# A change to a kernel

A Trainium2 kernel in Tile. Each change is traced through the code before it is run; then its result is given, and at the end why.

## The inputs

From the reference program:

~~~python
D_MODEL = 2048
BATCH = 1
SEQ = 256
DEPTH = 1
ATT_HEADS = 16
ATT_KV_HEADS = 2
HEAD_DIM = 64
ATT_WIDTH = ATT_HEADS * HEAD_DIM
KV_WIDTH = ATT_KV_HEADS * HEAD_DIM
GROUP = ATT_HEADS // ATT_KV_HEADS
WINDOW = 128
BLOCK = 128
ROT_DIM = HEAD_DIM // 4
ROPE_THETA = 500000.0
HG_HEADS = 8
HG_EXPAND = 128
HG_HEAD_V = 128
HG_F_WIDTH = HG_HEADS * HG_EXPAND
HG_V_WIDTH = HG_HEADS * HG_HEAD_V
CHUNK = 64
N_LB = DEPTH + 1
FFN_HIDDEN = ((8 * D_MODEL // 3 + 255) // 256) * 256
N_MOD = 6
IN_COLS = ATT_WIDTH + 2 * KV_WIDTH + 2 * HG_F_WIDTH + 2 * HG_V_WIDTH + 2 * D_MODEL
EPS = 1e-6
PLE_DIM = 256
ATT_HEAD_DIM = 64
ATT_WIDTH_2 = D_MODEL // 2
ATT_HEADS_2 = ATT_WIDTH_2 // ATT_HEAD_DIM
BAND_CHUNKS = 9
MAX_REL_DIST = 256
GLA_HEADS = 4
GLA_WIDTH = D_MODEL // 2
GLA_DV = GLA_WIDTH // GLA_HEADS
GLA_KEY_WIDTH = GLA_WIDTH // 2
GLA_DK = GLA_KEY_WIDTH // GLA_HEADS
GLA_GATE_RANK = 16
GLA_GATE_TAU = 16.0
MIX_WIDTH = ATT_WIDTH_2 + GLA_WIDTH
D_FF = 5632
CONV_WIDTH = 3
def setup_inputs(seed=0):
    out = dict(first_inputs(seed))
    for name, value in second_inputs(seed + 1).items():
        if name != "x":
            out[name + "_2"] = value
    return out
def setup_inputs(seed=0):
    import zlib
    import numpy as np
    out = dict(_drawn_inputs(seed))
    spreads = {}
    factors = {'attn_sinks': 2.68,
     'hg_lower_bounds': 3.502,
     'gla_norm_w_2': 3.563,
     'b_ffn_conv_2': 4.668,
     'norm_ple_w_2': 27.221,
     'att_rel_bias_2': 3.854}
    for name, (base, spread) in spreads.items():
        noise = np.random.default_rng([zlib.crc32(name.encode()), seed]).standard_normal(out[name].shape)
        drawn = base * np.exp(spread * noise) if base else spread * noise
        out[name] = __import__('jax').numpy.asarray(drawn.astype(out[name].dtype))
    for name, factor in factors.items():
        out[name] = (out[name] * factor).astype(out[name].dtype)
    return out
~~~

## The kernel

This version passes the check below. Parts that the changes do not touch are left out, as marked.

~~~python
from contextlib import ExitStack
import numpy as np
import concourse.bass as bass
import concourse.tile as tile
from concourse import mybir
F32 = mybir.dt.float32
F32R = mybir.dt.float32r
I32 = mybir.dt.int32
U8 = mybir.dt.uint8
AF = mybir.ActivationFunctionType
ALU = mybir.AluOpType
AX = mybir.AxisListType
PSUM = bass.MemoryType.PSUM
D = 2048
T = 256
# ... lines 16 to 22 stand in the diff
def _ffn(name, w_up, w_down):
    out = []
    for pi, (t0, nt) in enumerate(PARTS):
        for i in range(nt // 2):
            c = 128 * (t0 + 2 * i)
            out.append((f"{name}u{t0 // 2 + i}", w_up, _r(c, 256) + _r(FF + c, 256), _r(0, KD), "A"))
        for j in range(4):
            out.append((f"{name}d{pi}_{j}", w_down, _r(512 * j, 512), _r(t0, nt), "A"))
    return out
def _groups():
    g = []
    al = _r(0, KD)
    def w1(name, c, n, form="A"):
        g.append((name, "w_in", _r(c, n), al, form))
    w1("st", 2304, 1024, "S")
    g[-1][2].extend(_r(3328, 1024))
    w1("q0", 0, 512)
    w1("q1", 512, 512)
    w1("kv", 1024, 256)
    w1("qh0", 1280, 512, "C")
    w1("qh1", 1792, 512, "C")
    for j in range(4):
        w1(f"ga{j}", 5376 + 512 * j, 512, "C")
        g.append((f"ya{j}", "w_attn_proj", _r(512 * j, 512), _r(0, 8), "C"))
    w1("g0", 4352, 512, "C")
    w1("g1", 4864, 512, "C")
    for j in range(4):
        w1(f"gh{j}", 7424 + 512 * j, 512, "C")
        g.append((f"yh{j}", "w_hgrn_proj", _r(512 * j, 512), _r(0, 8), "C"))
    for j in range(4):
        g.append((f"o{j}", "w_out", _r(512 * j, 512), al, "A"))
    for j in range(4):
        g.append((f"pp{j}", "w_ple_proj_2", _r(512 * j, 512), _r(0, 2), "C"))
    g += _ffn("f", "w_ffn_in", "w_ffn_out")
    def w2(name, c, n, form="A"):
        g.append((name, "w_in_2", _r(c, n), al, form))
    w2("kg", 3584, 512)
    w2("qg", 3072, 512)
    w2("lr", 6144, 128)
    w2("vg0", 4096, 512, "B")
    w2("vg1", 4608, 512, "B")
    for j in range(2):
        w2(f"ka{j}", 1024 + 512 * j, 512)
        w2(f"qa{j}", 512 * j, 512)
        w2(f"va{j}", 2048 + 512 * j, 512, "B")
    w2("rg0", 5120, 512)
    w2("rg1", 5632, 512)
    for j in range(4):
        g.append((f"p{j}", "w_out_2", _r(512 * j, 512), _r(0, 4) + _r(8, 8) + _r(4, 4), "A"))
    g += _ffn("s", "w_ffn_up_2", "w_ffn_down_2")
    for j in range(4):
        g.append((f"pg{j}", "w_ple_gate_2", _r(512 * j, 512), al, "A"))
# ... lines 75 to 77 left out
    for gi, (name, w, cols, kts, form) in enumerate(_groups()):
# ... lines 79 to 87 left out
def _pack_weights(inputs):
# ... lines 89 to 91 left out
    for i, (gi, kts, rng, _, _) in enumerate(hus):
        name, w, cols, _, _ = groups[gi]
        cols = cols[rng[0]:rng[1]]
# ... lines 95 to 107 left out
        for j, kt in enumerate(kts):
# ... lines 109 to 122 left out
NV = _o
LEVELS = (1, 2, 4, 8, 16, 32)
def _consts():
# ... lines 126 to 128 left out
    ones = np.ones((128, 128), np.float32)
# ... lines 130 to 147 left out
    cf = np.concatenate([ident, ones, rot, swap, band, small], axis=1)
# ... lines 149 to 157 left out
    cu = np.concatenate([x.astype(np.int32) for x in masks], axis=1)
    return cf, cu
NCF = 128 * 4 + 256 + 8
NCU = 128 * 6 + 256 + 256
def _pack(inputs):
    a = {k: np.asarray(v) for k, v in inputs.items()}
    vec = np.empty((128, NV), np.float32)
    for n, c in _VECS:
        v = a[n].reshape(-1, 128)
        vec[:, _VOFF[n]:_VOFF[n] + c] = v.T
    ada = np.ascontiguousarray(a["w_ada"][0].T).reshape(96, 128, 2048)
    xT = np.ascontiguousarray(a["x"][0].T.reshape(KD, 128, T).transpose(1, 0, 2))
    pT = np.ascontiguousarray(a["p_2"][0, 0].T.reshape(2, 128, T).transpose(1, 0, 2))
    cf, cu = _consts()
    return {
        "x": xT, "p": pT, "c": a["c"].reshape(1, D), "pos": a["positions"].reshape(1, T),
        "ada": ada, "w": _pack_weights(a), "vec": vec,
        "sink": a["attn_sinks"].reshape(1, 16), "bias": a["att_rel_bias_2"][0],
        "gup": a["w_gla_gate_up_2"][0], "cf": cf, "cu": cu,
    }
_SHAPES = {
    "x": (128, KD, T), "p": (128, 2, T), "c": (1, D), "pos": (1, T), "ada": (96, 128, 2048),
    "w": (len(_half_units()) // 2, 128, 2048), "vec": (128, NV), "sink": (1, 16),
    "bias": (16, 513), "gup": (16, 512), "cf": (128, NCF), "cu": (128, NCU),
}
class Tiles:
    def __init__(self, model, name, width, dt=F32):
        self.model, self.name, self.width, self.dt = model, name, width, dt
        self.per = 1024 // width
        self.slots = {}
    def __getitem__(self, kt):
        i = kt // self.per
        if i not in self.slots:
            self.slots[i] = self.model.slot(self.name, self.dt).rearrange("p (k c) -> p k c", c=self.width)
        return self.slots[i][:, kt % self.per, :]
class Model:
    def __init__(self, ctx, tc, ins, out, dbg=None):
# ... lines 195 to 203 stand in the diff
        self.pst = pool("pst", 6, space=PSUM)
        self.pmi = pool("pmi", 2, space=PSUM)
        self.n = 0
        self.bgq = []
# ... lines 208 to 211 left out
    def nm(self, s):
        self.n += 1
        return f"{s}_{self.n}"
    def t(self, tag="t", shape=(128, 256), dt=F32, **k):
        return self.tp.tile(list(shape), dt, tag=tag, name=self.nm(tag), **k)
    def m(self, tag, shape, dt=F32, bufs=1):
        return self.mp.tile(list(shape), dt, tag=tag, name=self.nm(tag), bufs=bufs)
    def slot(self, name, dt=F32):
        return self.s4.tile([128, 1024], dt, tag="s4", name=self.nm(name))
    def f32s(self, name):
        return Tiles(self, name, 256)
    def hls(self, name):
        return Tiles(self, name, 512, F32R)
    def misc(self):
        return self.pmi.tile([128, 512], F32, tag="mi", name=self.nm("mi"))
    def act(self, out, in_, func=AF.Copy, **k):
        self.nc.scalar.activation(out=out, in_=in_, func=func, **k)
    def tt(self, out, a, b, op):
        self.nc.vector.tensor_tensor(out=out, in0=a, in1=b, op=op)
    def add(self, out, a, b):
        self.tt(out, a, b, ALU.add)
    def mul(self, out, a, b):
        self.tt(out, a, b, ALU.mult)
# ... lines 235 to 243 left out
    def mm(self, out, lhsT, rhs, start=True, stop=True):
        self.nc.tensor.matmul(out, lhsT, rhs, start=start, stop=stop, skip_group_check=True)
    def vcol(self, name, i):
        o = _VOFF[name] + i
        return self.vec[:, o:o + 1]
    def vcols(self, name, i, n):
        o = _VOFF[name] + i
        return self.vec[:, o:o + n]
    def split(self, dst, kt, src):
        d = dst[kt]
        self.act(d[:, 0:256], src)
        self.sub(d[:, 256:512], src, d[:, 0:256].bitcast(F32))
    def lin(self, ps, out=None):
# ... lines 257 to 259 left out
            out = self.t()
        self.add(out, ps[:, 0:256], lo)
        return out
    def rstd_from(self, ps, dim, out):
# ... lines 264 to 295 stand in the diff
        self.cu = self.cst.tile([128, NCU], U8, name="cu")
        self.ST = [self.cst.tile([128, 256], F32, name=f"ST{i}") for i in range(2)]
        self.scr = self.dram.tile([4, 128, 1024], F32, name="scr")
    def setup_late(self):
        nc, ins = self.nc, self.ins
        for i in range(2):
            cu = self.slot("cu", I32)[:, 0:NCU // 2]
            nc.sync.dma_start(cu, ins["cu"][:, NCU // 2 * i:NCU // 2 * (i + 1)])
            nc.vector.tensor_copy(self.cu[:, NCU // 2 * i:NCU // 2 * (i + 1)], cu)
        self.sink = self.cst.tile([128, 16], F32, name="sink")
        nc.sync.dma_start(self.sink, ins["sink"].to_broadcast([128, 16]))
        for s in self.ST:
            nc.vector.memset(s, 0.0)
    def x(self, kt):
        return self.xt[kt]
    def plan(self):
        self.groups, self.hus = _groups(), _half_units()
        self.gidx = {g[0]: i for i, g in enumerate(self.groups)}
        gstart = {}
        for i, h in enumerate(self.hus):
            if h[2]:
                gstart[self.groups[h[0]][0]] = i
        at = {}
        def spread(units, a, b):
            for n, u in enumerate(units):
                i = a + (b - a) * n // len(units)
                at.setdefault(i, []).append(u)
        for kt in range(KD):
            at[2 * kt] = [kt, 16 + kt]
        nb = gstart["pp0"] - 8
        spread(_r(32, 48), gstart["q0"], nb)
        spread(_r(80, 16), gstart["fu0"], gstart["fu7"])
        self.seq = []
        for i in range(len(self.hus)):
            for u in at.get(i, []):
                self.seq.append(("a", u))
            self.seq.append(("h", i))
        self.loads = []
        for kind, i in self.seq:
            if kind == "a":
                self.loads.append((kind, i))
            elif i % 2 == 0:
                self.loads.append((kind, i // 2))
        self.lp = self.ld_done = self.sp = 0
        self.raw, self.conv = {}, {}
        self.cv_done = 0
        self.hd = {}
    def load_ahead(self, n=3):
        while self.lp < len(self.loads) and self.lp < self.ld_done + n:
            kind, i = self.loads[self.lp]
            r = self.rawp.tile([128, 2048], F32, tag="raw", name=self.nm("raw"))
            self.nc.sync.dma_start(r, self.ins["ada" if kind == "a" else "w"][i])
            self.raw[(kind, i)] = r
            self.lp += 1
    def do_ada(self, u):
        r = self.raw.pop(("a", u))
        acc = self.m("adac", (128, 1), bufs=4)
        ttr = self.nc.vector.tensor_tensor_reduce
        ttr(r[:, 0:1024], r[:, 0:1024], self.crow[0], 1.0, self.vcol("b_ada", u), ALU.mult, ALU.add, acc)
        ttr(r[:, 1024:2048], r[:, 1024:2048], self.crow[1], 1.0, acc, ALU.mult, ALU.add, self.mod[:, u:u + 1])
        self.ld_done += 1
    def do_conv(self, i):
        r = self.raw[("h", i // 2)][:, 1024 * (i % 2):1024 * (i % 2) + 1024]
        hi = self.cv.tile([128, 1024], F32R, tag="hi", name=self.nm("hi"))
        lo = self.cv.tile([128, 1024], F32R, tag="lo", name=self.nm("lo"))
        self.act(hi, r)
        self.sub(lo, r, hi.bitcast(F32))
        self.conv[i] = (hi, lo)
        if i % 2:
            self.raw.pop(("h", i // 2))
            self.ld_done += 1
    def convert_to(self, i):
        while self.cv_done <= min(i, len(self.hus) - 1) and self.sp < len(self.seq):
            kind, k = self.seq[self.sp]
            self.load_ahead()
            if kind == "a":
                self.do_ada(k)
            else:
                self.do_conv(k)
                self.cv_done = k + 1
            self.sp += 1
            self.load_ahead()
    def do_mm(self, i):
        gi, kts, rng, first, last = self.hus[i]
        name, _, cols, allk, form = self.groups[gi]
        nc_ = rng[1] - rng[0]
        hi, lo = self.conv.pop(i)
        hi = hi.rearrange("p (k c) -> p k c", c=nc_)
        lo = lo.rearrange("p (k c) -> p k c", c=nc_)
        if form == "S":
            sub = [("C", 0, 8)] if rng[0] == 0 else [("B", 0, 2), ("B", 512, 2)]
        else:
            sub = [(form, 0, nc_ // 128 if form != "B" else 2)]
        if first:
            gps = []
            for f, c0, nb in sub:
# ... lines 392 to 395 left out
                else:
                    gps += [self.bank(misc=(form == "S" and c0 == 512)) for _ in range(nb)]
            if form == "S" and rng[0]:
# ... lines 399 to 401 left out
        bank = self.gps2 if form == "S" and rng[0] else self.gps
        rt = self.rhs
        n = 0
        for f, c0, nb in sub:
            for b in range(nb):
                ps = bank[n]
                n += 1
                for j, kt in enumerate(kts):
                    st = first and j == 0
                    en = last and j == len(kts) - 1
                    xt = rt[kt]
                    if f == "B":
                        xh, xl = xt[:, 128 * b:128 * b + 128], xt[:, 256 + 128 * b:384 + 128 * b]
                        self.mm(ps, xh, hi[:, j, c0:c0 + 512], st, False)
                        self.mm(ps, xh, lo[:, j, c0:c0 + 512], False, False)
                        self.mm(ps, xl, hi[:, j, c0:c0 + 512], False, en)
                        continue
                    wh, wl = hi[:, j, 128 * b:128 * b + 128], lo[:, j, 128 * b:128 * b + 128]
                    if f == "A":
                        self.mm(ps, wh, xt, st, False)
                        self.mm(ps[:, 0:256], wl, xt[:, 0:256], False, en)
                    else:
                        self.mm(ps, wh, xt[:, 0:256], st and b % 2 == 0, False)
                        self.mm(ps, wh, xt[:, 256:512], False, False)
                        self.mm(ps, wl, xt[:, 0:256], False, en)
    def bank(self, misc=False):
        if misc:
            return self.misc()
        return self.pst.tile([128, 512], F32, tag="st", name=self.nm("st"))
    def later(self, d, fn, *a):
        self.pending.append([d, lambda: fn(*a)])
    def bg_step(self):
# ... lines 434 to 440 left out
        while self.bgq:
            kind = self.bgq[0][0]
            stag = {"att": 2, "hgrn": 8, "gla": 3, "misc": 99}[kind]
            if any(a[0] == kind and a[2] < stag for a in self.active):
                break
            self.active.append(self.bgq.pop(0) + [0])
# ... lines 447 to 452 left out
    def ensure(self, cond):
        while not cond():
            assert self.bgq or self.active or self.pending
            self.bg_step()
    def bg_drain(self):
        self.ensure(lambda: not (self.bgq or self.active or self.pending))
# ... lines 459 to 465 stand in the diff
            if form == "S":
                if rng[0] == 0:
                    self.start_tile(kts[0])
                    if kts[0] == 1:
                        self.setup_late()
                first = first and rng[0] == 0
# ... lines 472 to 478 stand in the diff
            self.bg_step()
        self.finish()
    def before(self, name):
        pre = name.rstrip("0123456789_")
# ... lines 483 to 487 left out
            self.rhs = self.attn
        elif name == "g1":
            self.ensure(lambda: self.hg_done >= 8)
        elif pre == "yh":
# ... lines 492 to 499 stand in the diff
        elif pre in ("fd", "sd"):
            self.rhs = self.hid
        elif name == "kg":
            self.post_ffn()
            self.rhs = self.h
        elif name == "rg0":
            pass
        elif name == "p0":
            self.ensure(lambda: self.att2_done == 8)
            self.rhs = self.yhl
        elif name == "su0" or name == "pg0":
            self.h = self.hn
            self.rhs = self.h
    def after(self, name, ps):
        pre = name.rstrip("0123456789_")
        getattr(self, "af_" + pre)(name[len(pre):], ps)
    def square_to(self, acc, src, first):
        if first:
            self.act(acc, src, AF.Square)
        else:
            sq = self.t()
            self.act(sq, src, AF.Square)
            self.add(acc, acc, sq)
    def col_sum(self, acc):
        r = self.misc()
        self.mm(r[:, 0:256], self.ones, acc)
        return r[:, 0:256]
    def first_sums(self):
        sq = [self.slot("sq") for _ in range(2)]
        for i in range(4):
            src = self.xt.slots[i].rearrange("p k c -> p (k c)")
            if i < 2:
                self.act(sq[i], src, AF.Square)
            else:
                w = self.slot("sq")
                self.act(w, src, AF.Square)
                self.add(sq[i - 2], sq[i - 2], w)
        self.add(sq[0], sq[0], sq[1])
        self.add(sq[0][:, 0:512], sq[0][:, 0:512], sq[0][:, 512:1024])
        self.x_sum = self.m("k1", (128, 256), bufs=5)
        self.add(self.x_sum, sq[0][:, 0:256], sq[0][:, 256:512])
    def start_tile(self, kt):
# ... lines 542 to 547 stand in the diff
        G = self.G[:, kt:kt + 1]
        self.stt(G, self.mod[:, 16 + kt:17 + kt], 1.0, self.vcol("g_pre_mix", kt), ALU.add, ALU.mult)
        self.norm_tile(kt, G, self.mod[:, kt:kt + 1])
    def norm_tile(self, kt, G, shift):
        n = self.t()
        self.mul(n, self.x(kt), self.rstd)
        d = self.h[kt]
        self.act(d[:, 0:256], n, AF.Identity, scale=G, bias=shift)
        h = self.t()
        self.act(h, n, AF.Identity, scale=G, bias=shift)
        self.sub(d[:, 256:512], h, d[:, 0:256].bitcast(F32))
    def lower_bounds(self):
# ... lines 560 to 567 left out
        self.add(w[:, 0, :], w[:, 1, :], w[:, 2, :])
        self.nc.vector.reciprocal(w[:, 0, :], w[:, 0, :])
        self.mul(self.lb, w[:, 1, :], w[:, 0, :])
        self.ts(self.omlb, self.lb, -1.0, ALU.mult, 1.0, ALU.add)
    def rope_tables(self):
        pi = self.t(dt=I32)
        self.nc.sync.dma_start(pi, self.ins["pos"].to_broadcast([128, T]))
        rr = self.m("k1", (128, 256), bufs=5)
        pf, ang, fr = self.t("sum", bufs=4), self.t("sum", bufs=4), self.t("sum", bufs=4)
        ahi = self.m("X", (128, 256), F32R, bufs=4)
        self.nc.vector.tensor_copy(pf, pi)
        self.ts(ang, pf, self.invf, ALU.mult)
# ... lines 580 to 583 left out
        cs, rem = [], inv2pi
        for _ in range(4):
# ... lines 586 to 588 left out
            cs.append(float(c))
            rem -= c
        magic = 1.5 * 2.0 ** 23
        terms = [(ahi.bitcast(F32), cs[0]), (ahi.bitcast(F32), cs[1]), (alo, cs[0]),
                 (ahi.bitcast(F32), cs[2]), (alo, cs[1]), (ahi.bitcast(F32), cs[3]), (alo, cs[2])]
        acc = None
        def frac(dst, v):
            k = self.t()
            self.ts(k, v, magic, ALU.add)
            self.ts(k, k, magic, ALU.subtract)
            self.sub(dst, v, k)
        for n, (a, c) in enumerate(terms):
# ... lines 601 to 632 left out
    def af_q(self, rest, ps):
# ... lines 634 to 640 left out
        for b in range(4):
            q = self.qT[4 * j + b]
            self.later(1 + b, self.rope, q, q)
    def af_kv(self, rest, ps):
        self.kr = [self.m("k1", (128, 256), bufs=5) for _ in range(2)]
        self.vn = self.m("k1", (128, 256), bufs=5).rearrange("p (a b) -> p a b", a=2)
# ... lines 647 to 654 left out
        def g():
            r = self.misc()
            self.mm(r[:, 0:256], self.swap, self.kr[0])
# ... lines 658 to 661 left out
        self.later(1, f)
        self.later(2, g)
    def softmax_max(self, mx, nh, sink=None):
# ... lines 665 to 670 left out
        self.ts(w[:, 0, :], mx, -1.0, ALU.mult)
        return w
    def softmax_exp(self, lm, w, nh, sink=None):
        if sink is not None:
            self.act(w[:, 1, :], w[:, 1, :], AF.Exp)
        for h in range(nh):
            for t in range(2):
                sl = lm[:, h, 0:256] if t == 0 else lm[:, h, 256:384]
                c = 2 * h + t
                self.act(sl, sl, AF.Exp, bias=w[:, 0, c:c + 1], accum_out=w[:, 2, c:c + 1])
    def softmax_den(self, w, sink=None):
        if sink is not None:
            self.add(w[:, 2, :], w[:, 2, :], w[:, 1, :])
        self.nc.vector.reciprocal(w[:, 3, :], w[:, 2, :])
    def p_transpose(self, P):
        PT = self.m("PT", (128, 2, 384))
        for e in range(2):
            r = self.misc()
            for a in range(3):
                self.nc.tensor.transpose(r[:, 128 * a:128 * a + 128], P[:, e, 128 * a:128 * a + 128], self.ident)
            self.act(PT[:, e, :], r[:, 0:384])
# ... lines 692 to 703 stand in the diff
        lm = self.m("lm", (128, 2, 384), bufs=2)
        mx = self.m("mx", (128, 4), bufs=2)
        sink = self.sink[:, 2 * i:2 * i + 2]
        ttr = self.nc.vector.tensor_tensor_reduce
        for e in range(2):
# ... lines 709 to 712 left out
            self.mm(r[:, 0:256], q[:, 128:256], kk)
            self.mm(r[:, 256:384], q[:, 0:128], kk[:, 0:128], False)
            ttr(lm[:, e, 0:256], r[:, 0:256], self.band, 0.125, -3.0e38, ALU.add, ALU.max, mx[:, 2 * e:2 * e + 1])
            ttr(lm[:, e, 256:384], r[:, 256:384], self.band[:, 128:256], 0.125, -3.0e38, ALU.add, ALU.max,
                mx[:, 2 * e + 1:2 * e + 2])
        w = self.softmax_max(mx, 2, sink)
        yield
        self.softmax_exp(lm, w, 2, sink)
        yield
# ... lines 722 to 726 left out
        yield
        PT = self.p_transpose(lm)
        yield
        def vfun(e, tt):
            g = (2 * i + e) // 8
            return self.vn[:, tt, 64 * g:64 * g + 64]
        self.pv(PT, vfun, self.attn[i])
        self.att_done += 1
        if self.dbg and i == 7:
            for n in range(4):
                self.dbg(f"attn{n}", self.attn.slots[n])
    def af_st(self, rest, ps):
        self.fT = self.f32s("fT")
        self.iv = [self.slot("iv").rearrange("p (a c) -> p a c", a=2) for _ in range(2)]
        for b in range(8):
            self.act(self.fT[b], ps[b], AF.Sigmoid)
        for j in range(2):
            for tt in range(2):
                self.act(self.iv[j][:, tt, :], self.gps2[2 * j + tt])
        self.lower_bounds()
        self.rope_ready = False
        self.bgq.append(["misc", self.rope_tables()])
# ... lines 749 to 755 left out
    def hgrn(self, h):
# ... lines 757 to 760 left out
        self.act(F, sig, AF.Identity, scale=self.omlb[:, h:h + 1], bias=self.lb[:, h:h + 1])
        self.mul(X[:, 0:256], q, F)
        self.act(X[:, 256:512], F, AF.Identity, scale=-1.0, bias=self.one)
        def ap(tile_, off, dims):
            b = tile_[:, off:off + 1]
            return bass.AP(tensor=b.tensor, offset=b.offset, ap=[list(b.ap[0])] + dims)
        def up(X, F, m):
            n = 256 // (2 * m)
            Y = self.m("X", (128, 512), bufs=4) if m < 32 else self.m("X64", (128, 512))
            self.tt(ap(Y, m, [[256 - m, 2], [2 * m, n], [1, m]]), ap(X, m, [[256 - m, 2], [2 * m, n], [1, m]]),
                    ap(F, 0, [[1, 2], [2, n], [0, m]]), ALU.mult)
# ... lines 772 to 776 left out
        def score(r, off, X, m):
            for p in range(2):
                rhs = X[:, 128 * p:128 * p + 128].rearrange("p (b two m) -> p b two m", two=2, m=m)[:, :, 1, :]
                self.mm(r[:, off + 64 * p:off + 64 * p + 64], X[:, 256 + 128 * p:384 + 128 * p], rhs,
                        off == 0 and p == 0)
        def put(r, off, m):
            li = LEVELS.index(m)
            self.nc.vector.copy_predicated(
                ST.rearrange("p (b two m) -> p b two m", two=2, m=m)[:, :, 1, :],
                self.cu[:, 128 * li:128 * li + 128].rearrange("p (b m) -> p b m", m=m),
# ... lines 787 to 789 left out
        yield
# ... lines 791 to 793 left out
        for p in range(2):
            self.mm(r[:, 256 + 128 * p:384 + 128 * p], X1[:, 256 + 128 * p:384 + 128 * p],
# ... lines 796 to 866 left out
    def af_g(self, rest, ps):
# ... lines 868 to 870 left out
        for b in range(4):
            g = self.t("sum", bufs=4)
            self.act(g, ps[b], AF.Sigmoid)
            self.later(2 + b // 2, self.hg_out, 4 * j + b, g)
    def hg_out(self, h, g):
        self.stt(g, self.fT[h], self.vcol("hg_norm", 0), g, ALU.mult, ALU.mult)
        self.split(self.ohl, h, g)
    def af_yh(self, rest, ps):
# ... lines 879 to 881 left out
        for b in range(4):
            w = self.t("sum", bufs=4)
            self.mul(w, ps[b], self.sg[b])
            def f(w=w, kt=4 * j + b):
                self.add(w, w, self.mg[kt])
                self.split(self.mhl, kt, w)
            self.later(1 + b // 2, f)
    def af_o(self, rest, ps):
        j = int(rest)
        if j == 0:
            self.ys = self.f32s("y")
            self.acc = self.m("k1", (128, 256), bufs=5)
        for b in range(4):
# ... lines 895 to 897 left out
            if j == 3:
                self.square_to(self.acc, y, False)
            else:
                self.later(2, self.square_to, self.acc, y, kt == 0)
    def residual(self, gate0, gname, kts):
        if kts[0] == 0:
            self.gg = self.m("gg", (128, 16))
            self.mul(self.gg, self.mod[:, gate0:gate0 + 16], self.vcols(gname, 0, 16))
        for kt in kts:
            w = self.t()
            self.mul(w, self.ys[kt], self.rstd)
            self.stt(self.x(kt), w, self.gg[:, kt:kt + 1], self.x(kt), ALU.mult, ALU.add)
    def pre_ple(self):
        self.pT = self.m("lm", (128, 2, 256), bufs=2)
        self.nc.sync.dma_start(self.pT, self.ins["p"])
# ... lines 913 to 919 stand in the diff
            self.rstd_from(self.col_sum(self.acc), D, self.rstd)
        st = self.slot("pps").rearrange("p (k t) -> p k t", k=4)
        for b in range(4):
            self.act(st[:, b, :], ps[b])
        self.nc.sync.dma_start(self.scr[j].rearrange("p (k t) -> p k t", k=4), st)
    def pre_ffn(self):
        self.G = self.m("G", (128, 16))
        self.stt(self.G, self.mod[:, 64:80], 1.0, self.vcols("g_pre_ffn", 0, 16), ALU.add, ALU.mult)
        r = self.misc()
        for kt in range(KD):
# ... lines 930 to 932 left out
            self.mm(r[:, 0:256], self.ones, sq, kt == 0, kt == KD - 1)
        if self.dbg:
            for i in range(4):
                self.dbg(f"x1_{i}", self.xt.slots[i])
        self.rstd_from(r[:, 0:256], D, self.rstd)
        self.h = self.hls("h")
        ntile = lambda kt: self.norm_tile(kt, self.G[:, kt:kt + 1], self.mod[:, 48 + kt:49 + kt])
        for kt in range(4):
            ntile(kt)
        for kt in range(4, KD):
            self.later(kt // 2 - 1, ntile, kt)
    def hid_put(self, tile_i, src):
        self.split(self.hid, tile_i, src)
    def af_fu(self, rest, ps):
        i = int(rest)
        if 2 * i in [p[0] for p in PARTS]:
# ... lines 949 to 958 left out
                self.hid_put(2 * i + b, ss[b])
        self.later(1, f)
        self.later(2, g)
    def af_fd(self, rest, ps):
# ... lines 963 to 971 stand in the diff
            if pi == 0:
                self.lin(ps[b], y)
                continue
            s = self.lin(ps[b], self.t("sum", bufs=4))
            if end:
                self.add(y, y, s)
# ... lines 978 to 984 stand in the diff
        self.new_h()
        def tile_(kt):
            self.residual(80, "g_post_ffn", [kt])
            self.h_tile("norm_mix_w_2", kt)
        for kt in range(4):
            tile_(kt)
        for kt in range(4, KD):
            self.later(kt // 2 - 1, tile_, kt)
        for kt in range(KD):
            self.later(8 + kt // 2, self.x_square, kt)
        self.later(17, self.x_rstd)
        self.later(18, self.rstd_natural)
        self.h = self.hn
        if self.dbg:
            self.later(18, lambda: [self.dbg(f"x2_{i}", self.xt.slots[i]) for i in range(4)])
    def new_h(self):
        self.hn = self.hls("h")
    def h_tile(self, gname, kt):
        d, g = self.hn[kt], self.vcol(gname, kt)
        self.act(d[:, 0:256], self.x(kt), AF.Copy, scale=g)
        self.stt(d[:, 256:512], self.x(kt), g, d[:, 0:256].bitcast(F32), ALU.mult, ALU.subtract)
    def x_square(self, kt):
        if kt == 0:
            self.acc = self.m("k1", (128, 256), bufs=5)
        self.square_to(self.acc, self.x(kt), kt == 0)
    def x_rstd(self):
        self.rstd_from(self.col_sum(self.acc), D, self.rstd)
# ... lines 1012 to 1016 left out
    def rmul(self, out, s, scale=None):
        if scale is None:
            self.mul(out, s, self.rstd)
        else:
            self.stt(out, s, scale, self.rstd, ALU.mult, ALU.mult)
    def linr(self, ps, out, scale=None, d=1):
        s = self.lin(ps, self.t("sum", bufs=4))
        self.later(d, self.rmul, out, s, scale)
    def af_kg(self, rest, ps):
        self.gup = self.slot("gup")[0:16, 0:512]
        self.nc.sync.dma_start(self.gup, self.ins["gup"])
        self.qg, self.kg = self.f32s("qg"), self.f32s("kg")
        for b in range(4):
            k = self.kg[b]
            self.lin(ps[b], k)
            self.later(12, self.rmul, k, k)
    def af_qg(self, rest, ps):
        for b in range(4):
            q = self.qg[b]
            self.lin(ps[b], q)
            self.later(4, self.rmul, q, q, 128.0 ** -0.5)
# ... lines 1038 to 1050 left out
    def gla(self, h):
# ... lines 1052 to 1061 left out
        self.act(b, b, AF.Ln, bias=self.one)
# ... lines 1063 to 1091 left out
        self.nc.vector.copy_predicated(ST, self.cu[:, 1024:1280], r[:, 0:256])
        yield
        S = self.slot("Sg")[:, 0:768].rearrange("p (a b) -> p a b", a=3)
# ... lines 1095 to 1097 left out
        self.mm(ra[:, 0:256], ke[0:64, 0:128], vs[0:64, 0, :])
        self.mm(rb[:, 0:256], ke[64:128, 0:128], vs[64:128, 0, :])
        self.mm(ra[:, 256:512], ke[0:64, 128:256], vs[0:64, 1, :], False)
        self.nc.vector.tensor_copy(S[:, 0, :], ra[:, 0:256])
        self.stt(S[:, 1, :], S[:, 0, :], dec[:, 1:2], rb[:, 0:256], ALU.mult, ALU.add)
        self.stt(S[:, 2, :], S[:, 1, :], dec[:, 2:3], ra[:, 256:512], ALU.mult, ALU.add)
        yield
        o = self.misc()
        for e in range(2):
            for p in range(2):
                self.mm(o[:, 256 * e + 128 * p:256 * e + 128 * p + 128], vs[:, p, 128 * e:128 * e + 128],
                        ST[:, 128 * p:128 * p + 128], e == 0 and p == 0, False)
            for c in range(1, 4):
                self.mm(o[:, 256 * e + 64 * c:256 * e + 64 * c + 64], S[:, c - 1, 128 * e:128 * e + 128],
# ... lines 1112 to 1116 left out
        yield
        r = self.misc()
        self.mm(r[:, 0:256], self.ones, sq[:, 0:256], True, False)
        self.mm(r[:, 0:256], self.ones, sq[:, 256:512], False, True)
        rs = self.m("F1", (128, 256))
        self.act(rs, r[:, 0:256], AF.Sqrt, scale=1.0 / 256, bias=self.eps)
        yield
# ... lines 1124 to 1126 left out
        if self.dbg and h == 3:
            for n in range(2):
                self.dbg(f"og{n}", self.og.slots[n])
# ... lines 1130 to 1135 left out
        self.qa = self.f32s("qa")
        for b in range(4):
            self.linr(ps[b], self.qa[b], 0.125)
    def af_va(self, rest, ps):
        j = int(rest)
# ... lines 1141 to 1162 stand in the diff
            q = qt[64 * e:64 * e + 64, :]
            self.mm(r[:, 0:256], q[:, 128:256], kk)
            self.mm(r[:, 256:384], q[:, 0:128], kk[:, 128:256], False)
            ttr(lm[:, e, 0:256], r[:, 0:256], bias[e], 1.0, -3.0e38, ALU.add, ALU.max, mx[:, 2 * e:2 * e + 1])
# ... lines 1167 to 1172 stand in the diff
        self.softmax_den(w)
        P = self.slot("P")[:, 0:768].rearrange("p (a b) -> p a b", a=2)
        for e in range(2):
            self.act(P[:, e, 255::-1], lm[:, e, 0:256], AF.Copy, scale=w[:, 3, 2 * e:2 * e + 1])
            self.act(P[:, e, 383:255:-1], lm[:, e, 256:384], AF.Copy, scale=w[:, 3, 2 * e + 1:2 * e + 2])
        yield
        PT = self.p_transpose(P)
        yield
        def vfun(e, tt):
            c = 64 * (2 * i + e)
            return va[:, tt, c:c + 64]
        self.pv(PT, vfun, self.yhl[4 * j + i])
        self.att2_done += 1
        if self.dbg and self.att2_done == 8:
            for n in range(4):
                self.dbg(f"ya2_{n}", self.yhl.slots[n])
    def af_rg(self, rest, ps):
# ... lines 1190 to 1192 left out
        for b in range(4):
            kt = 4 * j + b
            s = self.lin(ps[b], self.t("sum", bufs=4))
            self.later(1, self.rmul, s, s)
            self.later(2, self.act, s, s, AF.Silu)
            self.later(3, self.gla_out, kt, s)
    def gla_out(self, kt, s):
        self.stt(s, self.og[kt], self.vcol("gla_norm_w_2", kt % 2), s, ALU.mult, ALU.mult)
        self.split(self.yhl, 8 + kt, s)
    def x_tile(self, kt, s, gname):
        self.add(self.x(kt), self.x(kt), s)
        self.later(1, self.h_tile, gname, kt)
        self.later(2 + kt % 4, self.x_square, kt)
    def af_p(self, rest, ps):
# ... lines 1207 to 1209 left out
        for b in range(4):
            kt = 4 * j + b
            s = self.lin(ps[b], self.t("sum", bufs=4))
            self.later(1, self.x_tile, kt, s, "norm_ffn_w_2")
        if j == 3:
            self.later(7, self.x_rstd)
            if self.dbg:
                self.later(7, lambda: [self.dbg(f"x3_{i}", self.xt.slots[i]) for i in range(4)])
    def af_su(self, rest, ps):
        i = int(rest)
        if 2 * i in [p[0] for p in PARTS]:
# ... lines 1221 to 1224 left out
        def tap(c, o):
            self.stt(aa[c], us[c][:, o:o + 256], self.vcol("w_ffn_conv_2", 88 * o + bi[c]), aa[c], ALU.mult, ALU.add)
        def w1():
            for c in range(4):
                u = self.m("X", (128, 512), bufs=4)[:, 0:258]
                us.append(u)
                self.nc.gpsimd.memset(u[:, 0:2], 0.0)
                self.rmul(u[:, 2:258], ss[c])
        def w2():
            for c in range(4):
                a = self.t("sg", bufs=4)
                aa.append(a)
                self.act(a, us[c][:, 2:258], AF.Identity, scale=self.vcol("w_ffn_conv_2", 176 + bi[c]),
                         bias=self.vcol("b_ffn_conv_2", bi[c]))
        def w3():
# ... lines 1240 to 1242 left out
        def w4():
# ... lines 1244 to 1247 left out
                tap(c, 0)
        def w5():
            for b in range(2):
                self.mul(aa[b], aa[b], aa[2 + b])
        def w6():
            for b in range(2):
                self.hid_put(2 * i + b, aa[b])
        for d, f in enumerate((w1, w2, w3, w4, w5, w6)):
# ... lines 1256 to 1262 stand in the diff
                self.pps[4 * a]
                self.nc.sync.dma_start(self.pps.slots[a], self.scr[a].rearrange("p (k t) -> p k t", k=4))
# ... lines 1265 to 1275 stand in the diff
    def af_pg(self, rest, ps):
        j = int(rest)
        ss = [self.lin(ps[b], self.t("sum", bufs=4)) for b in range(4)]
        def w1():
# ... lines 1280 to 1282 left out
        def w2():
            for b in range(4):
                kt = 4 * j + b
                self.mul(ss[b], ss[b], self.pps[kt])
                self.add(self.x(kt), self.x(kt), ss[b])
        def w3():
            if j == 0:
                self.acc = self.m("k1", (128, 256), bufs=5)
            for b in range(4):
                kt = 4 * j + b
                self.square_to(self.acc, self.x(kt), kt == 0)
        for d, f in enumerate((w1, w2, w3)):
            self.later(d + 1, f)
    def finish(self):
        self.bg_drain()
        self.x_rstd()
        for i in range(4):
            for kt in range(4 * i, 4 * i + 4):
                x = self.x(kt)
                self.stt(x, x, self.vcol("final_norm_w_2", kt), self.rstd, ALU.mult, ALU.mult)
            self.nc.sync.dma_start(self.out[:, 4 * i:4 * i + 4, :], self.xt.slots[i])
def build(tc, ins, out, dbg=None):
    with ExitStack() as ctx:
        ctx.enter_context(tc.manual_schedule())
        Model(ctx, tc, ins, out, dbg).run()
def kernel(**inputs):
# ... lines 1309 to 1312 left out
    for name, a in _pack(inputs).items():
        arrays[f"in_{name}_dram"] = a
        args[name] = nc.dram_tensor(f"in_{name}_dram", a.shape, mybir.dt.from_np(a.dtype), kind="ExternalInput").ap()
    out = nc.dram_tensor("out_0_dram", (128, KD, T), F32, kind="ExternalOutput").ap()
# ... lines 1317 to 1321 left out
~~~

## The check

Each version is built for the chip and then run in the instruction-level simulator with its race detector on. The run must end, and the outputs must be finite and agree with the reference within bounds. A version can fail by a data race, a semaphore race, a deadlock, NaN or inf, wrong values, a read of memory that it has not written, or a refusal by the build. The simulator fills memory that was never written with NaN and refuses most reads of bytes that still belong to an earlier tile. Tile gives a tile its slot at its first write; tiles of one tag take their slots in the order in which the code first writes them, while other ready work may be reordered; a deadlock over slots is found when the kernel is built.

## Change 1, to the kernel above

~~~diff
--- before.py
+++ after.py
@@ -16,7 +16,7 @@
 KD = D // 128
 FF = 5632
 EPS = 1e-6
-PARTS = ((0, 16), (16, 16), (32, 12))
+PARTS = ((0, 12), (12, 12), (24, 10), (34, 10))
 NEG = -1.0e30
 def _r(a, n):
     return list(range(a, a + n))
@@ -195,9 +195,9 @@
         self.tc, self.nc, self.ins, self.out, self.dbg = tc, tc.nc, ins, out, dbg
         pool = lambda name, bufs, **k: ctx.enter_context(tc.tile_pool(name=name, bufs=bufs, **k))
         self.cst = pool("cst", 1)
-        self.s4 = pool("s4", 26)
+        self.s4 = pool("s4", 24)
         self.rawp = pool("raw", 3)
-        self.cv = pool("cv", 3)
+        self.cv = pool("cv", 4)
         self.tp = pool("tp", 6)
         self.dram = ctx.enter_context(tc.tile_pool(name="dram", bufs=1, space=bass.MemoryType.DRAM))
         self.mp = pool("mp", 1)
@@ -264,32 +264,35 @@
         sq = self.t()
         self.act(sq, ps, AF.Sqrt, scale=1.0 / dim, bias=self.eps)
         self.nc.vector.reciprocal(out, sq)
-    def make_crow(self):
+    def make_crow(self, c1):
         self.crow = [self.slot("crow") for _ in range(2)]
-        c1 = self.slot("c1")
         for i in range(2):
-            self.nc.sync.dma_start(c1[0:1, :], self.ins["c"][:, 1024 * i:1024 * i + 1024])
             for j in range(2):
                 r = self.misc()
-                self.mm(r, self.ones[0:1, :], c1[0:1, 512 * j:512 * j + 512])
+                self.mm(r, self.ones[0:1, :], c1[i][0:1, 512 * j:512 * j + 512])
                 self.act(self.crow[i][:, 512 * j:512 * j + 512], r)
+    def load_x(self):
+        self.xt = self.f32s("x")
+        for i in range(4):
+            self.xt[4 * i]
+            self.nc.sync.dma_start(self.xt.slots[i], self.ins["x"][:, 4 * i:4 * i + 4, :])
     def setup(self):
         nc, ins = self.nc, self.ins
+        c1 = self.slot("c1"), self.slot("c1")
+        for i in range(2):
+            nc.sync.dma_start(c1[i][0:1, :], ins["c"][:, 1024 * i:1024 * i + 1024])
         cf = self.cst.tile([128, NCF], F32, name="cf")
         self.cf = cf
         nc.sync.dma_start(cf, ins["cf"])
-        self.xt = self.f32s("x")
-        for i in range(4):
-            self.xt[4 * i]
-            nc.sync.dma_start(self.xt.slots[i], ins["x"][:, 4 * i:4 * i + 4, :])
         self.vec = self.cst.tile([128, NV], F32, name="vec")
+        nc.sync.dma_start(self.vec, ins["vec"])
         self.ident, self.ones = cf[:, 0:128], cf[:, 128:256]
         self.rot, self.swap, self.band = cf[:, 256:384], cf[:, 384:512], cf[:, 512:768]
         self.invf, self.rm, self.rm1 = cf[:, 768:769], cf[:, 769:770], cf[:, 770:771]
         self.eps, self.one = cf[:, 771:772], cf[:, 772:773]
-        self.make_crow()
-        nc.sync.dma_start(self.vec, ins["vec"])
         self.load_ahead()
+        self.load_x()
+        self.make_crow(c1)
         self.mod = self.cst.tile([128, 96], F32, name="mod")
         self.rstd = self.cst.tile([128, 256], F32, name="rstd")
         self.rnat = self.cst.tile([128, 2], F32, name="rnat")
@@ -459,7 +462,6 @@
     def run(self):
         self.plan()
         self.setup()
-        self.first_sums()
         for i, (gi, kts, rng, first, last) in enumerate(self.hus):
             self.convert_to(i)
             name, form = self.groups[gi][0], self.groups[gi][4]
@@ -472,7 +474,7 @@
                 last = last and rng[0] > 0
             if first:
                 self.before(name)
-            self.convert_to(i + 2)
+            self.convert_to(i + 3)
             self.do_mm(i)
             if last:
                 self.after(name, self.gps)
@@ -492,8 +494,11 @@
             self.rhs = self.ohl
         elif name == "o0":
             self.rhs = self.mhl
+        elif name == "o1":
+            self.load_x()
+            self.pre_ple()
         elif name == "pp0":
-            self.pre_ple()
+            self.rhs = self.phl
         elif name == "fu0":
             self.pre_ffn()
             self.rhs = self.h
@@ -542,6 +547,7 @@
         if kt == 0:
             self.G = self.m("G", (128, 16))
             self.convert_to(0)
+            self.first_sums()
             self.rstd_from(self.col_sum(self.x_sum), D, self.rstd)
             self.h = self.hls("h")
             self.rhs = self.h
@@ -692,12 +698,10 @@
         return PT
     def pv(self, PT, vfun, d):
         o = self.misc()
-        for e in range(2):
-            oe = o[64 * e:64 * e + 64]
-            v0, v1 = vfun(e, 0), vfun(e, 1)
-            self.mm(oe[:, 128:256], v0, PT[:, e, 0:128], True, False)
-            self.mm(oe[:, 128:256], v1, PT[:, e, 128:256], False, True)
-            self.mm(oe[:, 0:128], v0, PT[:, e, 256:384], False, True)
+        cols = (slice(128, 256), slice(128, 256), slice(0, 128))
+        for n in range(3):
+            for e in range(2):
+                self.mm(o[64 * e:64 * e + 64, cols[n]], vfun(e, n % 2), PT[:, e, 128 * n:128 * n + 128], n == 0, n > 0)
         self.act(d[:, 0:256], o[:, 0:256])
         self.sub(d[:, 256:512], o[:, 0:256], d[:, 0:256].bitcast(F32))
     def attention1(self, i):
@@ -913,7 +917,6 @@
         self.phl = self.hls("phl")
         for kt in range(2):
             self.split(self.phl, kt, self.pT[:, kt, :])
-        self.rhs = self.phl
     def af_pp(self, rest, ps):
         j = int(rest)
         if j == 0:
@@ -963,9 +966,9 @@
         pi, j = map(int, rest.split("_"))
         if pi == 0 and j == 0:
             self.ys = self.f32s("y")
-        if pi == 2 and j == 0:
+        if pi == len(PARTS) - 1 and j == 0:
             self.acc = self.m("k1", (128, 256), bufs=5)
-        end = pi == 2 and j == 3
+        end = pi == len(PARTS) - 1 and j == 3
         for b in range(4):
             kt = 4 * j + b
             y = self.ys[kt]
@@ -978,7 +981,7 @@
                 self.square_to(self.acc, y, False)
             else:
                 self.later(1, self.add, y, y, s)
-                if pi == 2:
+                if pi == len(PARTS) - 1:
                     self.later(2, self.square_to, self.acc, y, kt == 0)
     def post_ffn(self):
         self.rstd_from(self.col_sum(self.acc), D, self.rstd)
@@ -1141,22 +1144,28 @@
         if j == 0:
             self.yhl = self.hls("yhl")
             self.att2_done = 0
+            self.bias = {}
+            self.bias_load(0)
+            self.bias_load(1)
         va = self.slot("va").rearrange("p (a c) -> p a c", a=2)
         for tt in range(2):
             self.act(va[:, tt, :], ps[tt], AF.Copy, scale=self.rnat[:, tt:tt + 1])
         self.bgq += [["att", self.attention2(j, i, self.qa[i], self.ka[i], va)] for i in range(4)]
-    def bias_load(self, h):
-        c = self.m("k1", (128, 256), bufs=5)
+    def bias_load(self, pair):
         src = self.ins["bias"]
-        self.nc.sync.dma_start(c, bass.AP(tensor=src.tensor, offset=src.offset + 513 * h + 129, ap=[[1, 128], [1, 256]]))
-        self.nc.vector.memset(c[0:64, 0:64], NEG)
-        return c
+        cs = []
+        for h in (2 * pair, 2 * pair + 1):
+            c = self.m("k1", (128, 256), bufs=5)
+            self.nc.sync.dma_start(c, bass.AP(tensor=src.tensor, offset=src.offset + 513 * h + 129,
+                                              ap=[[1, 128], [1, 256]]))
+            self.nc.gpsimd.memset(c[0:64, 0:64], NEG)
+            cs.append(c)
+        self.bias[pair] = cs
     def attention2(self, j, i, qt, kt, va):
-        bias = [self.bias_load(8 * j + 2 * i + e) for e in range(2)]
-        yield
         lm = self.m("lm", (128, 2, 384), bufs=2)
         mx = self.m("mx", (128, 4), bufs=2)
         ttr = self.nc.vector.tensor_tensor_reduce
+        bias = self.bias.pop(4 * j + i)
         for e in range(2):
             r = self.misc()
             kk = kt[64 * e:64 * e + 64, :]
@@ -1167,6 +1176,8 @@
             ttr(lm[:, e, 256:384], r[:, 256:384], bias[e][:, 0:128], 1.0, -3.0e38, ALU.add, ALU.max,
                 mx[:, 2 * e + 1:2 * e + 2])
         w = self.softmax_max(mx, 2)
+        if 4 * j + i + 2 < 8:
+            self.bias_load(4 * j + i + 2)
         yield
         self.softmax_exp(lm, w, 2)
         yield
@@ -1256,7 +1267,7 @@
             self.later(d + 1, f)
     def af_sd(self, rest, ps):
         pi, j = map(int, rest.split("_"))
-        if pi == 2 and j == 0:
+        if pi == len(PARTS) - 1 and j == 0:
             self.new_h()
             self.pps = self.f32s("pp")
             for a in range(4):
@@ -1265,11 +1276,11 @@
         for b in range(4):
             kt = 4 * j + b
             s = self.lin(ps[b], self.t("sum", bufs=4))
-            if pi == 2:
+            if pi == len(PARTS) - 1:
                 self.later(1, self.x_tile, kt, s, "norm_ple_w_2")
             else:
                 self.later(1, self.add, self.x(kt), self.x(kt), s)
-        if pi == 2 and j == 3:
+        if pi == len(PARTS) - 1 and j == 3:
             self.later(7, self.x_rstd)
             if self.dbg:
                 self.later(7, lambda: [self.dbg(f"x4_{i}", self.xt.slots[i]) for i in range(4)])
~~~

### Trace

1. The diff, hunk by hunk.
- `PARTS` becomes (0,12), (12,12), (24,10), (34,10).
- `s4` goes 26→24 and `cv` 3→4 (tags hi, lo).
- `make_crow` takes two `c1` slots, `load_x` is new, and the setup DMA order changes.
- `first_sums` moves from `run` into `start_tile(0)`.
- `convert_to(i + 2)` becomes `convert_to(i + 3)`.
- At "o1" there are `load_x()` and `pre_ple()`; "pp0" only sets `self.rhs = self.phl`.
- `pv` interleaves the two halves of one PSUM bank.
- `pi == 2` becomes `len(PARTS) - 1` in `af_fd` and `af_sd`.
- Bias pairs (tag k1, 5 bufs) are prefetched; their memset goes to gpsimd.

2. Setup. Do the reads follow their writers? `c1[i][0:1, :]` is written by DMA and only row 0 is read. `self.ones` comes from `cf`, loaded before `make_crow`. `vec` is loaded before the first `do_ada`. `first_sums` reads `self.xt.slots[i]`, all four filled by `load_x`, and `x_sum` is written before `col_sum(self.x_sum)`. This closes.

3. Space. `s4` loses 2 × 4096 B per partition. `cv` gains one buffer in each of hi and lo, 2 × 4096 B. The net is zero bytes. `convert_to(i + 3)` before `do_mm(i)` keeps units i to i+3 alive, four, against four buffers.

4. Second x load. Is the first copy altered before "o1"? The printed writers of x are `residual` and later code, after the o groups, so the input is still the right data. The old tiles end at `norm_tile`. At "o1" the live slots are about 8 (mhl), up to 4 (ys), 4 (x), 1 (phl) and 2 (crow), below 24. `pT` takes an `lm` buffer after first-layer attention is over. `rhs` stays `mhl` because `pre_ple` no longer sets it, and "pp0" sets it. No fault shows.

5. `pv`. For n=0, both e write columns 128:256 with start; n=1 accumulates there; n=2 writes columns 0:128 without start. Does the start of e=1 clear the bits of e=0? The Trainium skill's PSUM page states that the zero region is the bank times the 32-partition quadrants written. e=0 covers quadrants 0 and 1, e=1 covers 2 and 3. The operands match the old ones: v0, v1, v0 with `PT` columns 0, 128, 256. The sums stay right.

6. Bias prefetch. `bias_load(0)` and `(1)` take four k1 tiles. Pair 0 has its last read in the `ttr` calls, then `bias_load(2)` takes two more: pairs 1 and 2 live, four of five. At j=0, i=3 pair 5 is loaded, and j=1, i=0 pops pair 4. All eight pairs are loaded before being popped. The gpsimd memset is on fp32 SBUF, which is legal. Whether `gla` holds k1 tiles lies in lines left out.

7. `PARTS`, indices. 12+12+10+10 = 44 tiles. Group numbers u run 0–5, 6–11, 12–16, 17–21, so "fu7" exists, and a new `hid` starts at i = 0, 6, 12, 17. The ada units 80–95 are spread up to fu7, now past fd0, but the first reader is `post_ffn` at "kg". Crow's two slots therefore live longer: x 4, h 8, crow 2, hid 6, ys 3 give 23 during fd0_3; ys slot 3 comes after its matmuls. 24 suffices.

8. `PARTS`, timing in the first FFN. `af_fu` issues `self.later(1, f)` and `self.later(2, g)`, and `hid_put` runs in this short chain. A down group of 10 tiles has 512 columns, so 1024 // 512 = 2 k-tiles per half unit, five half units. The last two tiles are read in half unit 4, well after two steps. This closes.

9. `PARTS`, timing in the second FFN. `af_su` queues w1 to w6 with `self.later(d + 1, f)`, so w6, which holds `hid_put(2 * i + b, aa[b])`, has delay 6. `before` for sd does only `self.rhs = self.hid`, with no `ensure`. `run` calls `do_mm(i)`, then `after`, then a single `bg_step()` per half unit. The question is whether w6 comes before the matmuls that read its tiles.
 - Part (0,12): last up group su5, its final unit at iteration N. `bg_step` at N runs w1; sd units 0 to 4 at N+1 to N+5 run w2 to w6. Unit 5 at N+6 reads `hid[10]`, `hid[11]`, just after w6. This is ordered, with no margin.
 - Part (24,10): su16 is to write `hid[32]`, `hid[33]`. At N w1 runs; sd units 0 to 3 (tiles 24–31) at N+1 to N+4 run w2 to w5. Unit 4 at N+5 calls `do_mm` with kts 32, 33 before that iteration's `bg_step`, which is the one that runs w6.
 - Part (34,10): su21 and `hid[42]`, `hid[43]` show the same order.

10. Could a hidden line fire w6 one step earlier? The body of `bg_step` that counts `pending` is left out. The old last part (32,12) passes, which needs w6 by the sixth step; firing in the fifth would need a delay of d to mean d−1 steps, while d=1 already falls in the first step available. Nothing printed suggests that. The rule "delay d runs in the d-th `bg_step`" fits the passing code exactly.

11. What the early read meets. `xt = rt[kt]` with kt=32 goes through `Tiles.__getitem__`, whose slot index is 32 // 2 = 16. That index is not yet in `slots`, so a fresh `s4` tile is requested and its first access in program order is the matmul's read. The writer, `split` in w6, is issued later; dependency tracking can only order that write after the read. The bytes read were never written under that tile.

12. Weighing. Setup, `pv`, the bias prefetch, slot counts and the reload of x close. The sd groups of ten tiles read the last pair of `hid` one step before w6 issues the write, on every schedule, since it follows from issue order in the code. It would appear as a read of an unwritten tile, found by the build or by the simulator; refusal by the build or NaN is the nearest alternative.

Verdict before the run: it reads memory that it has not written, or goes out of bounds (chance of passing: 8 in 100).

### Result

The version read memory that it had not written, or went out of bounds.

~~~text
RuntimeError: Attempt to read data for sbuf tensor hid_4239_23939 (id: 3666) accessed memory that's potentially conflicting with
  - hid_3531_20055 (line 220, 
~~~

## Trying a fix

Steps 9 and 11 found it: `hid_4239_23939` is likely the tile that unit 4 of a ten-tile `sd` group reads unwritten; its bytes still belong to `hid_3531_20055`. The message is cut after line 220. Writing `hid` in `w5` supplies the missing step and keeps `PARTS`.

~~~diff
--- before.py
+++ after.py
@@ -1261,8 +1261,7 @@
             for b in range(2):
                 self.mul(aa[b], aa[b], aa[2 + b])
-        def w6():
             for b in range(2):
                 self.hid_put(2 * i + b, aa[b])
-        for d, f in enumerate((w1, w2, w3, w4, w5, w6)):
+        for d, f in enumerate((w1, w2, w3, w4, w5)):
             self.later(d + 1, f)
     def af_sd(self, rest, ps):
~~~

With delay 5 the write is issued in the `bg_step` of N+4, before `do_mm` at N+5 reads the last pair. Both multiplies still precede both splits, and no tile or buffer is added, so the slot counts stay at or below 24. In the first FFN delay 2 already suffices. The margin is again zero, resting on the delay rule of step 10; a later fault in the final down groups or the gate is the remaining risk, and a small one. Chance of passing: 86 in 100.

The patched version passed the check.

The pass confirms that issuing the write one step earlier cures the order; the patched version was not run on a chip. `PARTS` and the rest of the change stay, and no wait is added. It gives up the separate step for `hid_put`: multiplies and splits now share one `bg_step`. A down part of fewer than ten tiles would still read too early, since `before` has no `ensure` for sd. The pass does not prove `pv` or the bias prefetch separately.

## Why change 1 failed

The deciding rule is in the code. `before` for an sd group only sets `self.rhs = self.hid`, so issue order alone must put the last `hid_put` ahead of the matmul that reads its pair. The first kernel was protected by parts of 16 or 12 tiles, which gave at least six half units.

A chip would be harmed too (not run): the matmul is issued before the write, so it would multiply whatever bytes the slot held.

The trace in hindsight. The forecast was right, and step 9 decided it. Step 12 is too wide: "The sd groups of ten tiles read the last pair of `hid` one step before" holds only for the first group of each ten-tile part, j=0. Groups j=1 to 3 start at N+6 or later, after w6.

Step 10 could not see the left-out body of `bg_step` and inferred, from the old (32,12) part passing, that delay d runs in the d-th step; the failure and the pass of the patched version agree with that. Step 6 left the k1 use of `gla` open, in left-out lines; the patched version passed with the bias prefetch in place, so no fault showed there in this check.

To carry over. When a change shortens a matmul group whose operand is written by deferred steps, count the `bg_step` calls that run before the last pair is read, one after the final unit of the writing group and one for each half unit in between. For the shortest part, the delay of the step that writes the pair must not exceed that count; for ten tiles it is five.
